# A change to a kernel

A Trainium2 kernel in raw Bass. Each change is traced through the code before it is run; then its result is given, and at the end why.

## The inputs

From the reference program:

~~~python
D_MODEL = 1024
BATCH = 1
SEQ = 256
DEPTH = 2
CHUNK = 64
Q_BLOCK = 128
FOX_HEADS = 4
FOX_HEAD_DIM = 64
SB_HEADS = 4
SB_HEAD_DIM = 64
GDN_HEADS = 4
GDN_KEY_DIM = 128
GDN_VAL_DIM = 128
CONV_WIDTH = 4
FOX_W = FOX_HEADS * FOX_HEAD_DIM
SB_W = SB_HEADS * SB_HEAD_DIM
GDN_KW = GDN_HEADS * GDN_KEY_DIM
GDN_VW = GDN_HEADS * GDN_VAL_DIM
MIX_W = FOX_W + SB_W + GDN_VW
N_BRANCH = 3
FFN_HIDDEN = 2816
N_SUBLAYERS = 3
IN_SIZES = (FOX_W, FOX_W, FOX_W, FOX_HEADS,
            SB_W, SB_W, SB_W,
            2 * GDN_KW + GDN_VW, GDN_HEADS, GDN_HEADS,
            GDN_VW,
            N_BRANCH * D_MODEL)
IN_COLS = sum(IN_SIZES)
DEEPNORM_ALPHA = (2.0 * DEPTH) ** 0.25
DEEPNORM_BETA = (8.0 * DEPTH) ** -0.25
LN_EPS = 1e-5
RMS_EPS = 1e-6
kernel_name = 'hybrid_fox_sb_gdn_macaron_deepnorm'
_drawn_inputs = setup_inputs
def setup_inputs(seed: int = 0) -> dict:
    key = jax.random.key(seed)
    ks = jax.random.split(key, 20)
    f32 = jnp.float32
    def nrm(k, shape, s):
        return jax.random.normal(k, shape, f32) * s
    x = nrm(ks[0], (BATCH, SEQ, D_MODEL), 1.0)
    c = nrm(ks[1], (BATCH, D_MODEL), 1.0)
    w_ada = nrm(ks[2], (DEPTH, D_MODEL, N_SUBLAYERS * 3 * D_MODEL), 0.2 * D_MODEL ** -0.5)
    b_ada = nrm(ks[3], (DEPTH, N_SUBLAYERS * 3 * D_MODEL), 0.02)
    ln_g = 1.0 + nrm(ks[4], (DEPTH, N_SUBLAYERS, D_MODEL), 0.02)
    ln_b = nrm(ks[5], (DEPTH, N_SUBLAYERS, D_MODEL), 0.02)
    ffn_w_up = nrm(ks[6], (DEPTH, 2, D_MODEL, 2 * FFN_HIDDEN), D_MODEL ** -0.5)
    ffn_w_down = nrm(ks[7], (DEPTH, 2, FFN_HIDDEN, D_MODEL), DEEPNORM_BETA * FFN_HIDDEN ** -0.5)
    w_in = nrm(ks[8], (DEPTH, D_MODEL, IN_COLS), D_MODEL ** -0.5)
    b_forget = jax.random.uniform(ks[9], (DEPTH, FOX_HEADS), f32, 1.0, 5.0)
    conv_w = nrm(ks[10], (DEPTH, CONV_WIDTH, 2 * GDN_KW + GDN_VW), CONV_WIDTH ** -0.5)
    gdn_a_log = jnp.log(jax.random.uniform(ks[11], (DEPTH, GDN_HEADS), f32, 1.0, 16.0))
    dt = jnp.exp(jax.random.uniform(ks[12], (DEPTH, GDN_HEADS), f32, math.log(1e-3), math.log(1e-1)))
    gdn_dt_bias = dt + jnp.log(-jnp.expm1(-dt))
    gdn_norm_g = 1.0 + nrm(ks[13], (DEPTH, GDN_VAL_DIM), 0.02)
    w_branch = jnp.concatenate([nrm(ks[14], (DEPTH, FOX_W, D_MODEL), FOX_W ** -0.5),
                                nrm(ks[15], (DEPTH, SB_W, D_MODEL), SB_W ** -0.5),
                                nrm(ks[16], (DEPTH, GDN_VW, D_MODEL), GDN_VW ** -0.5)], axis=1)
    w_o = nrm(ks[17], (DEPTH, D_MODEL, D_MODEL), DEEPNORM_BETA * D_MODEL ** -0.5)
    return {'x': x, 'c': c, 'w_ada': w_ada, 'b_ada': b_ada, 'ln_g': ln_g, 'ln_b': ln_b,
            'ffn_w_up': ffn_w_up, 'ffn_w_down': ffn_w_down, 'w_in': w_in, 'b_forget': b_forget,
            'conv_w': conv_w, 'gdn_a_log': gdn_a_log, 'gdn_dt_bias': gdn_dt_bias,
            'gdn_norm_g': gdn_norm_g, 'w_branch': w_branch, 'w_o': w_o}
def setup_inputs(seed=0):
    import zlib
    import numpy as np
    out = dict(_drawn_inputs(seed))
    spreads = {}
    factors = {'b_ada': 3.203, 'gdn_norm_g': 8.0}
    for name, (base, spread) in spreads.items():
        noise = np.random.default_rng([zlib.crc32(name.encode()), seed]).standard_normal(out[name].shape)
        drawn = base * np.exp(spread * noise) if base else spread * noise
        out[name] = __import__('jax').numpy.asarray(drawn.astype(out[name].dtype))
    for name, factor in factors.items():
        out[name] = (out[name] * factor).astype(out[name].dtype)
    return out
~~~

## The kernel

This version passes the check below. Parts that the changes do not touch are left out, as marked.

~~~python
import math
from contextlib import ExitStack
import concourse.bass as bass
from concourse import mybir
F32 = mybir.dt.float32
F32R = mybir.dt.float32r
ALU = mybir.AluOpType
ACT = mybir.ActivationFunctionType
AX = mybir.AxisListType
ds = bass.ds
P = 128
BIG = 1.0e30
LN_EPS = 1e-5
RMS_EPS = 1e-6
PER = {
    "prm_in": 64, "ln_rows": 96, "ln_rstd": 6, "ln_var": 6,
# ... lines 17 to 23 stand in the diff
    "yb_mm": 9, "o1_mm": 1, "o_T": 1, "merged_T": 2, "act_lo": 22, "act": 44, "mod_a": 6, "mod_cols": 3,
    "h_lo": 24, "w_lo": 204, "ln_gy": 12, "ln_sum": 12,
    "ln_bn": 12, "ln_mv": 6, "ln_x": 12, "convw": 1, "pad": 1, "sp_arg": 4, "sp_abs": 1, "sp": 1,
    "lg": 4, "beta1": 1, "beta": 1, "cum_mm": 1, "ccol": 1, "dec_arg": 1, "fox_b": 2, "nrm_c": 5,
    "fox_s": 2, "fox_max": 2, "fox_neg": 2, "fox_rec": 2, "fox_p": 2, "sb_z": 2, "sb_abs": 1, "sb_sp": 1,
    "sb_arg": 1, "g_em": 2, "g_a": 2, "g_mats": 2, "x_tmp": 4, "x_set": 2, "inv_x": 14,
    "ats": 10, "vnew": 3, "o_raw": 1, "o_lo": 2, "ggn": 1, "rhs1": 1,
    "q_s": 1, "y_ev": 12, "o_pre": 2, "o_ms": 2, "o_pw": 2, "o_gated": 2, "merged1": 4, "merged": 4, "m_lo": 2, "x_affine": 6,
}
OFF = {
    "w_used": 4, "ln_xt": 4, "mod_mm": 8, "act_lo": 2, "act": 2, "mod_a": 4,
    "mod_cols": 4, "h_f32": 8, "h_hi": 8, "h_lo": 8,
}
ONCE = ["col_tr", "col_red", "rows_in", "x_in", "first_row", "cols_T", "cols", "sc_ready", "pro", "ada", "gate_row", "gate_bc", "ada_in0",
        "ada_in1", "acc_row", "clr", "raw_in0", "raw_in1", "raw_in2", "raw_in3", "raw_in4", "early_mm",
        *(f"pro_in{u}" for u in range(6))]
def trunk(nc, x_in, c_in, w_ada, b_ada, ln_g, ln_b, w_up, w_down, w_in, b_forget, conv_w,
          a_log, dt_bias, norm_g, w_branch, w_o, out):
    _, SEQ, D = x_in.shape
    DEPTH = w_in.shape[0]
    HID = w_down.shape[2]
    TAPS = conv_w.shape[1]
    NT = SEQ // P
    KD = D // P
    KH = HID // P
    CW = 256
    NCH = HID // CW
    HEADS = 4
    DH = 64
    FOX_W = SB_W = HEADS * DH
    GW = HEADS * P
    PLACE = [0, 2, 1, 3]
    SCALE = DH ** -0.5
# ... lines 57 to 89 left out
    LEVELS = 6
# ... lines 91 to 111 left out
    with ctx:
# ... lines 113 to 125 left out
        ident = sb("ident", [P, P])
# ... lines 127 to 131 left out
        lev_t = sb("lev_t", [P, LEVELS, 64])
# ... lines 133 to 188 left out
        dec = sb("dec", [P, HEADS])
# ... lines 190 to 208 left out
        pt = ctx.enter_context(nc.psum_tensor("pt", [P, 4, 512], F32))
# ... lines 210 to 216 left out
        S = {name: ctx.enter_context(nc.semaphore("s_" + name)) for name in
             [*sorted(PER), *ONCE, "fills", "masks", "masks_done", "out"]}
        def counter(l):
            def at(name, k=1):
                return k if l is None else l * PER.get(name, 0) + (OFF.get(name, 0) + k)
# ... lines 222 to 224 left out
        def _(sp):
            def pair(dst, src, name):
# ... lines 227 to 249 left out
            for l in range(DEPTH):
# ... lines 251 to 258 left out
                def rows(w, u, r0):
                    free(u)
                    d = w_view(slot(u), 2)
                    pair([d[:, 0, :], d[:, 1, :]],
                         [w[l:l + 1, r0 + k * P:r0 + (k + 1) * P, :].rearrange("a p c -> (a p) c")
                          for k in (0, 1)], f"raw_in{slot(u)}")
                def up_unit(f, u, j, ui):
# ... lines 266 to 270 left out
                    pair([d[:, :, 0:CW], d[:, :, CW:2 * CW]], src, f"raw_in{slot(u)}")
# ... lines 272 to 278 left out
                def two(u, w, c0, c1):
# ... lines 280 to 282 left out
                    pair([d[:, :, 0:256], d[:, :, 256:512]], [r[:, :, c0:c0 + 256], r[:, :, c1:c1 + 256]],
                         f"raw_in{slot(u)}")
                def mixer():
# ... lines 286 to 288 left out
                    def chunk_unit(k, ui):
# ... lines 290 to 293 left out
                        else:
# ... lines 295 to 297 left out
                            pair([d[:, :, 0:4], d[:, :, 4:12]],
# ... lines 299 to 319 left out
            for t in range(NT):
                for n in (0, 1):
                    c = slice(n * 512, (n + 1) * 512)
# ... lines 323 to 326 left out
        def _(pool):
            pool.memset(ident[:, :], 0.0).then_inc(S["fills"], 1)
            pool.wait_ge(S["fills"], 1)
            pool.affine_select(out=ident[:, :], in_=ident[:, :], pattern=[[-1, P]], compare_op=ALU.not_equal, fill=1.0,
                               base=0, channel_multiplier=1).then_inc(S["masks"], 1)
            lev_w = aw[:, 0:(LEVELS + 1) * P].rearrange("p (v c) -> p v c", c=P)
            lev1_w = lev_w[:, LEVELS, :]
# ... lines 334 to 351 left out
            for lv in range(LEVELS):
                s = 1 << lv
                v = lev_w[:, lv, :].rearrange("p (b u r) -> p b u r", u=2, r=s)[:, :, 1, :]
# ... lines 355 to 357 left out
            pool.wait_ge(S["fills"], 9 + LEVELS)
            for lv in range(LEVELS):
                s = 1 << lv
                nb = P // (2 * s)
                v = lev_w[:, lv, :].rearrange("p (b u r) -> p b u r", u=2, r=s)[:, :, 1, :]
# ... lines 363 to 370 left out
            for b in (0, 1):
                r = slice(64 * b, 64 * b + 64)
                pool.tensor_copy(lev_t[r, :, :], lev_w[r, 0:LEVELS, r]).then_inc(S["fills"], 1)
                pool.tensor_copy(lev1[r, :], lev1_w[r, r]).then_inc(S["fills"], 1)
                pool.tensor_copy(ident2[r, :], ident[r, r]).then_inc(S["fills"], 1)
                pool.wait_ge(S["fills"], 12 + LEVELS + 3 * b)
# ... lines 377 to 391 left out
            for l in range(DEPTH):
# ... lines 393 to 410 left out
                def ln_rows(stage):
                    la, sa = divmod(stage, 3)
                    dst = last_rows if stage == STAGES - 1 else lnw
                    for n, src in enumerate((ln_g, ln_b)):
# ... lines 415 to 419 left out
                def o_pow():
                    for t in range(NT):
                        c = slice(4 * t, 4 * t + 4)
# ... lines 423 to 452 left out
        GD = {"x": 0, "xt": 1, "at": 2, "ats": 3, "m": 4, "it": 5}
        def gd(t, name):
            k = GD[name]
            return att[:, k, :] if t == 0 else scr[:, k * 512:(k + 1) * 512]
# ... lines 457 to 460 left out
        Q_M1 = [39 + 2 * lv for lv in range(LEVELS)]
        @block.scalar
        def _(act):
            act.wait_ge(S["cols_T"], 1)
            act.activation(sc[:, :], pg[:, 0, 0:KD], ACT.Silu).then_inc(S["sc_ready"], 1)
            def rows_copy(q):
                act.wait_ge(S["mod_mm"], 2 * q + 1)
                act.activation(part_rows, pt[:, 2 + q % 2, :], ACT.Copy).then_inc(S["pro"], 1)
            def modulate_first(q, t):
# ... lines 470 to 477 left out
                act.activation(hhi[:, 2 * q:2 * q + 2, t * P:(t + 1) * P],
                               lnw[:, t, q * QW:(q + 1) * QW].rearrange("p (k s) -> p k s", k=2),
                               ACT.Copy).then_inc(S["h_hi"], 1)
            def modulate(at, k, t, half):
                act.wait_ge(S["mod_cols"], at("mod_cols", k + 1))
                act.wait_ge(S["ln_xt"], at("ln_xt", 2 * (NT * k + t) + half + 1))
                for quarter in (2 * half, 2 * half + 1):
# ... lines 485 to 490 left out
                    act.activation(hhi[:, 2 * quarter:2 * quarter + 2, t * P:(t + 1) * P],
                                   lnw[:, t, quarter * 256:(quarter + 1) * 256].rearrange("p (k s) -> p k s", k=2),
                                   ACT.Copy).then_inc(S["h_hi"], 1)
            for l in range(DEPTH):
                at = counter(l)
                def split(h, size=1024):
# ... lines 497 to 501 left out
                    act.activation(hi_view(n)[:, 0:size], wraw[:, q, o:o + size], ACT.Copy).then_inc(S["w_hi"], 5 if h == 2 * U_M + 8 else 1)
# ... lines 503 to 509 left out
                def act_hi(f, c):
                    src = pt[:, c % 2, :].rearrange("p (k s) -> p k s", k=2)
                    act.wait_ge(S["act_T"], at("act_T", f * NCH + c + 1))
                    act.activation(athi[:, 2 * c:2 * c + 2, :], src, ACT.Copy).then_inc(S["act_hi"], 1)
                def gate_out(stage):
# ... lines 515 to 517 left out
                    act.activation(gate_row[:, :], pt[:, 2, 0:256], ACT.Copy).then_inc(S["gate_row"], 1)
# ... lines 519 to 576 left out
                def evac(k):
# ... lines 578 to 580 left out
                    if k in CONV_CH:
# ... lines 582 to 585 left out
                        ins = act.activation(pre_conv(j)[:, :, 4:260], two.rearrange("p b (c s) -> p (b c) s", c=2), ACT.Copy)
                    elif k == K_GG:
                        ins = act.activation(ggs[:, :, :], two, ACT.Silu)
                    elif k == K_P:
                        ins = act.activation(scr[:, 3840:4096], pg[:, b, 0:SEQ], ACT.Copy)
                    elif k == K_FV:
                        ins = act.activation(val, two, ACT.Copy)
                    elif k in (K_F, K_S):
                        a = 0 if k == K_F else 2
                        ins = act.activation(att[:, a:a + 2, :], two, ACT.Copy)
# ... lines 596 to 600 left out
                def small_in():
                    act.wait_ge(S["sm_T"], at("sm_T", 1))
                    act.activation(sm[:, :, :].rearrange("p t c -> p (t c)"), pt[:, 2, 32:56], ACT.Copy).then_inc(S["sm_in"], 1)
# ... lines 604 to 606 left out
                def conv_first(j):
                    act.wait_ge(S["mix_ev"], at("mix_ev", CONV_CH[j] + 1))
                    act.wait_ge(S["convw"], at("convw", 1))
                    for c in range(4):
                        ins = act.activation(post_conv(j)[:, c, :], pre_conv(j)[:, c, 1:1 + SEQ], ACT.Copy,
                                             scale=convw[:, 4 * j + c:4 * j + c + 1])
                    ins.then_inc(S["conv0"], 1)
                def squares(a, t, bank):
# ... lines 615 to 617 left out
                    for h in range(HEADS):
                        sl = slice(h * P, (h + 1) * P)
                        ins = act.activation(sq_out[:, t * 512:(t + 1) * 512][:, sl], pt[:, bank, sl], ACT.Square, accum_out=nrm[:, a, t, h:h + 1])
                    ins.then_inc(S["cv_sq"], 1)
                def k_copy():
                    act.wait_ge(S["norm_T"], at("norm_T", 1))
                    act.activation(kn[:, :, :].rearrange("p h s -> p (h s)"), pt[:, 0, :], ACT.Copy).then_inc(S["kv"], 1)
# ... lines 625 to 632 left out
                def col_exps():
# ... lines 634 to 636 left out
                    act.activation(dec[:, :], dtmp[:, :], ACT.Exp).then_inc(S["dec"], 1)
# ... lines 638 to 647 left out
                def fox_pt():
                    act.wait_ge(S["foxp_T"], at("foxp_T", 1))
                    act.activation(scr[:, 1536:2560], pt[:, 0:2, :].rearrange("p b s -> p (b s)"), ACT.Copy).then_inc(S["fox_pt"], 1)
                    act.activation(scr[:, 2560:3072], pt[:, 2, :], ACT.Copy).then_inc(S["fox_pt"], 1)
                def fox_o():
                    act.wait_ge(S["fox_pv"], at("fox_pv", 1))
                    act.activation(ot[:, 0:2, :], pt[:, 3, :].rearrange("p (k s) -> p k s", k=2), ACT.Copy).then_inc(S["o_ab"], 1)
                def sb_exp():
                    act.wait_ge(S["sb_z"], at("sb_z", 2))
                    act.wait_ge(S["fox_pv"], at("fox_pv", 1))
                    act.activation(scr[:, 1536:3072], scr[:, 0:1536], ACT.Abs).then_inc(S["sb_abs"], 1)
                    act.wait_ge(S["sb_abs"], at("sb_abs", 1))
                    act.activation(scr[:, 1536:3072], scr[:, 1536:3072], ACT.Exp, scale=-1.0).then_inc(S["sb_e"], 1)
                def sb_ln():
                    act.wait_ge(S["sb_e"], at("sb_e", 1))
                    act.activation(scr[:, 1536:3072], scr[:, 1536:3072], ACT.Ln, bias=1.0).then_inc(S["sb_l"], 1)
                def sb_w():
                    act.wait_ge(S["sb_arg"], at("sb_arg", 1))
                    act.activation(scr[:, 0:1536], scr[:, 0:1536], ACT.Exp).then_inc(S["sb_w"], 1)
                def sb_o():
                    act.wait_ge(S["sb_pv"], at("sb_pv", 1))
                    act.activation(ot[:, 2:4, :], pt[:, 3, :].rearrange("p (k s) -> p k s", k=2), ACT.Copy).then_inc(S["o_ab"], 1)
                def decays(t):
                    act.wait_ge(S["gram_mm"], at("gram_mm", t + 1))
                    for h in range(HEADS):
                        ins = act.activation(gd(t, "ats")[:, h * P:(h + 1) * P], pt[:, 2, h * P:(h + 1) * P], ACT.Abs,
                                             scale=-1.0, bias=ccol[:, 2 + t, h:h + 1])
                    ins.then_inc(S["g_abs"], 1)
                    act.wait_ge(S["g_abs"], at("g_abs", t + 1))
                    act.activation(gd(t, "ats"), gd(t, "ats"), ACT.Exp, scale=-1.0).then_inc(S["g_exp"], 1)
                def at_copy(t):
                    act.wait_ge(S["at_T"], at("at_T", t + 1))
                    src = pt[:, 3, :].rearrange("p (h b s) -> p b h s", h=HEADS, b=2)
                    dst = gd(t, "at").rearrange("p (b h s) -> p b h s", h=HEADS, b=2)
                    act.activation(dst[0:64, :, :, :], src[0:64, :, :, :], ACT.Copy)
                    act.activation(dst[64:P, 0, :, :], src[64:P, 1, :, :], ACT.Copy).then_inc(S["at"], 1)
                def kv():
                    act.wait_ge(S["kv_T"], at("kv_T", 1))
                    act.wait_ge(S["nrm_c"], at("nrm_c", 3))
                    for t in range(NT):
                        for h in range(HEADS):
# ... lines 689 to 699 stand in the diff
                def vnew_copy(n):
                    act.wait_ge(S["vnew_mm"], at("vnew_mm", n + 1))
                    act.wait_ge(*((S["o0_mm"], at("o0_mm", 1)) if n else (S["vnew"], at("vnew", 1))))
                    act.activation(scr[:, 3072:3584], pt[:, n, :], ACT.Copy).then_inc(S["vnew"], 1)
                def state_copy():
                    act.wait_ge(S["state_mm"], at("state_mm", 1))
                    act.activation(gd(0, "x"), pt[:, 1, :], ACT.Copy).then_inc(S["state"], 1)
                def q_state():
                    act.wait_ge(S["zq_mm"], at("zq_mm", 1))
                    act.wait_ge(S["egc"], at("egc", 1))
                    for h in range(HEADS):
                        sl = slice(h * P, (h + 1) * P)
                        ins = act.activation(gd(0, "at")[:, sl], pt[:, 3, sl], ACT.Copy, scale=egc[:, h:h + 1])
                    ins.then_inc(S["q_s"], 1)
                def o_sq(t):
                    act.wait_ge(*((S["o0_mm"], at("o0_mm", 1)) if t == 0 else (S["o_raw"], at("o_raw", 1))))
                    src = pt[:, 2, :] if t == 0 else lnw[:, 1, 0:512]
                    for h in range(HEADS):
                        ins = act.activation(gd(0, ("m", "it")[t])[:, h * P:(h + 1) * P], src[:, h * P:(h + 1) * P], ACT.Square,
                                             accum_out=oss[:, 4 * t + h:4 * t + h + 1])
                    ins.then_inc(S["o_ss"], 1)
                def c_hi():
                    act.wait_ge(S["o_T"], at("o_T", 1))
                    act.activation(oab[:, 4:8, :], pt[:, 0:2, :].rearrange("p b (k s) -> p (b k) s", k=2),
                                   ACT.Copy).then_inc(S["o_hi"], 1)
                def merged_hi(t):
                    act.wait_ge(S["merged_T"], at("merged_T", t + 1))
                    act.activation(hhi[:, :, t * P:(t + 1) * P],
                                   pt[:, 2 * t:2 * t + 2, :].rearrange("p b (k s) -> p (b k) s", k=4), ACT.Copy).then_inc(S["m_hi"], 1)
                def mixer():
                    for q in range(SLOTS):
                        if q in EV_Q and q not in (4, 36):
# ... lines 732 to 808 left out
        def _(pe):
            pe.wait_ge(S["masks"], 1)
            pe.wait_ge(S["rows_in"], 32)
            pe.transpose(pg[:, 0, 0:KD], gatebc[0:8, 384:512], ident[0:8, 0:8]).then_inc(S["w_used"], 4)
            pe.transpose(pg[:, 1, 0:2 * KD], gatebc[0:16, 512:640], ident[0:16, 0:16]).then_inc(S["cols_T"], 1)
# ... lines 814 to 831 left out
            def first_x(q):
                if q >= 2:
                    pe.wait_ge(S["h_f32"], 2 * (q - 2) + 2)
                for t in range(NT):
                    for c in (0, 1):
                        ins = pe.transpose(pt[:, q % 2, t * QW + c * P:t * QW + (c + 1) * P],
                                           x[:, t, q * QW + c * P:q * QW + (c + 1) * P], ident[:, :])
# ... lines 839 to 850 left out
            def x_transposes(t, k):
                for c in range(KD):
                    if c % 4 == 0:
                        pe.wait_ge(S["ln_x"], 2 * (NT * k + t) + c // 4 + 1)
                    ins = pe.transpose(pt[:, 2 * t + c // 4, (c % 4) * P:(c % 4 + 1) * P],
                                       x[:, t, c * P:(c + 1) * P], ident[:, :])
# ... lines 857 to 864 left out
            pe.transpose(pg[:, 3, 0:48], gatebc[0:48, 0:128], ident[0:48, 0:48])
            pe.transpose(pg[:, 3, 48:96], gatebc[0:48, 128:256], ident[0:48, 0:48])
            pe.transpose(pg[:, 3, 96:192], gatebc[0:96, 256:384], ident[0:96, 0:96]).then_inc(S["cols_T"], 1)
            for l in range(DEPTH):
                at = counter(l)
                def mm3(out_ap, a, b, first, last, group=False):
                    for n, (i, j) in enumerate(((0, 0), (0, 1), (1, 0))):
# ... lines 872 to 886 left out
                def act_transposes(c):
                    for t in range(NT):
                        for k in (0, 1):
                            ins = pe.transpose(pt[:, c % 2, k * SEQ + t * P:k * SEQ + (t + 1) * P],
                                               act_t[:, t, k * P:(k + 1) * P], ident[:, :])
                    ins.then_inc(S["act_T"], 1)
                def early_chunks():
                    for h in range(2 * QUARTERS):
# ... lines 895 to 899 left out
                        for c in range(EARLY):
                            w = [v[:, :, c * CW:(c + 1) * CW] for v in (hi, lo)]
                            for t in range(NT):
# ... lines 903 to 908 left out
                                if h == 2 * QUARTERS - 1:
                                    if t == 0:
                                        ins.then_inc(S["up_mm"], 1)
                                    elif c == 0:
# ... lines 913 to 922 left out
                def first_chunk(h0, s):
                    for t in range(NT):
                        for q in range(4):
# ... lines 926 to 930 left out
                            elif q == 3:
# ... lines 932 to 1014 left out
                def chunk_half(i, half, ts=(0, 1)):
# ... lines 1016 to 1021 left out
                    elif (ui, half) == (0, 0) and k >= 2:
# ... lines 1023 to 1033 left out
                    elif k == K_P:
# ... lines 1035 to 1061 left out
                def as_row(out_ap, a, h):
                    return pe.transpose(out_ap, ccol[:, a, h:h + 1].broadcast_to((P, P)), ident[:, :])
# ... lines 1064 to 1085 left out
                def fox_T():
                    pe.wait_ge(S["fox_p"], at("fox_p", 2))
                    for h in range(HEADS):
                        o0 = pt[:, h // 2, (h % 2) * SEQ:(h % 2 + 1) * SEQ]
                        p1 = scr[:, 512 + h * SEQ:512 + (h + 1) * SEQ]
                        pe.transpose(o0[:, 0:P], scr[:, h * P:(h + 1) * P], ident[:, :])
                        pe.transpose(o0[:, P:SEQ], p1[:, 0:P], ident[:, :])
                        ins = pe.transpose(pt[:, 2, h * P:(h + 1) * P], p1[:, P:SEQ], ident[:, :])
# ... lines 1094 to 1147 left out
                def k_T():
                    pe.wait_ge(S["conv_silu"], at("conv_silu", 2))
                    pe.wait_ge(S["sb_arg"], at("sb_arg", 1))
                    for t in range(NT):
                        for h in range(HEADS):
                            ins = pe.transpose(hs(pt[:, t, :], h), kh(h, t), ident[:, :])
                    ins.then_inc(S["norm_T"], 1)
                def q_T(t, bank):
                    if t:
                        pe.wait_ge(S["at"], at("at", 2))
                    else:
                        pe.wait_ge(S["g_mats"], at("g_mats", 2))
                    for h in range(HEADS):
                        ins = pe.transpose(hs(pt[:, bank, :], h), qh(h, t), ident[:, :])
                    ins.then_inc(S["norm_T"], 1)
                def v_T():
                    pe.wait_ge(S["conv_silu"], at("conv_silu", 3))
                    pe.wait_ge(S["g_mats"], at("g_mats", 2))
                    for h in range(HEADS):
                        for t in range(NT):
                            ins = pe.transpose(hs(pt[:, 1 + t, :], h), cv[:, 2 * HEADS + h, t * P:(t + 1) * P], ident[:, :])
                    ins.then_inc(S["kv_T"], 1)
                def grams(t):
                    if t == 0:
                        pe.wait_ge(S["kv"], at("kv", 1))
                        pe.wait_ge(S["cv_sq"], at("cv_sq", 2))
                    else:
                        pe.wait_ge(S["g_mats"], at("g_mats", 1))
                    for h in range(HEADS):
                        as_row(hs(pt[:, 2, :], h), 2 + t, h)
                    for h in range(HEADS):
                        pe.matmul(hs(pt[:, 0, :], h), kh(h, t), kh(h, t), start=True, stop=True)
                    for h in range(HEADS):
                        ins = pe.matmul(hs(pt[:, 1, :], h), kh(h, t), qh(h, t), start=True, stop=True)
                    ins.then_inc(S["gram_mm"], 1)
                def a_T(t):
                    pe.wait_ge(S["g_a"], at("g_a", t + 1))
                    if t:
                        pe.wait_ge(S["at"], at("at", 1))
                    else:
                        pe.wait_ge(S["o_ab"], at("o_ab", 2))
# ... lines 1189 to 1194 stand in the diff
                            pe.wait_ge(S["kv"], at("kv", 2))
                            pe.wait_ge(S["cv_sq"], at("cv_sq", 3))
# ... lines 1197 to 1210 stand in the diff
                        pe.wait_ge(S["m1"], at("m1", 2 * (lv - 1) + t + 1))
                        if (lv, t) == (1, 1):
                            pe.wait_ge(S["cv_sq"], at("cv_sq", 4))
                        for h in range(HEADS):
                            c, ct = slice(64 * h, 64 * h + 64), slice(256 + 64 * h, 320 + 64 * h)
                            if lv == LEVELS:
# ... lines 1217 to 1229 stand in the diff
                def f2():
                    pe.wait_ge(S["vnew"], at("vnew", 1))
                    pe.wait_ge(S["inv_x"], at("inv_x", 14))
                    for h in range(HEADS):
                        ins = pe.matmul(hs(pt[:, 1, :], h), kn[:, h, :], hs(scr[:, 3584:4096], h), start=True, stop=True)
                    ins.then_inc(S["state_mm"], 1)
                    pe.wait_ge(S["vnew"], at("vnew", 2))
                    for h in range(HEADS):
                        ins = pe.matmul(hs(pt[:, 2, :], h), hs(gd(0, "it"), h), hs(scr[:, 3072:3584], h),
                                        start=True, stop=True)
                    ins.then_inc(S["o0_mm"], 1)
                def f3():
                    pe.wait_ge(S["state"], at("state", 1))
                    for h in range(HEADS):
                        pe.matmul(hs(pt[:, 0, :], h), kh(h, 1), hs(gd(0, "x"), h), start=True, stop=True)
                    for h in range(HEADS):
                        ins = pe.matmul(hs(pt[:, 3, :], h), qh(h, 1), hs(gd(0, "x"), h), start=True, stop=True)
                    ins.then_inc(S["zq_mm"], 1)
# ... lines 1248 to 1253 stand in the diff
                def f5():
                    pe.wait_ge(S["vnew"], at("vnew", 3))
                    for h in range(HEADS):
                        ins = pe.matmul(hs(pt[:, 0, :], h), hs(gd(1, "it"), h), hs(scr[:, 3072:3584], h),
                                        start=True, stop=True)
                    ins.then_inc(S["o1_mm"], 1)
                def o_T():
                    for t in range(NT):
                        pe.wait_ge(S["o_gated"], at("o_gated", t + 1))
                        for h in range(HEADS):
                            ins = pe.transpose(pt[:, h // 2, (h % 2) * SEQ + t * P:(h % 2) * SEQ + (t + 1) * P],
                                               hs(lnw[:, t, 512:1024], h), ident[:, :])
                    ins.then_inc(S["o_T"], 1)
                def merged_T(t):
                    pe.wait_ge(S["merged"], at("merged", 2 * t + 2))
                    for c in range(KD):
                        ins = pe.transpose(pt[:, 2 * t + c // 4, (c % 4) * P:(c % 4 + 1) * P],
                                           merged[:, t, c * P:(c + 1) * P], ident[:, :])
                    ins.then_inc(S["merged_T"], 1)
                def slot_work(q):
                    if q == 8:
                        small_T()
                    if q == 12:
                        cumulated()
                    if q == 13:
                        rows()
                    if q == 16:
                        fox_scores()
                    if q == 20:
                        fox_T()
                    if q == 22:
                        fox_pv()
# ... lines 1286 to 1302 left out
                    if q in Q_M1:
                        m1(Q_M1.index(q) + 1)
# ... lines 1305 to 1330 left out
                def branch_tile(br, nth, between=None):
# ... lines 1332 to 1337 left out
                    elif br == 1:
# ... lines 1339 to 1409 left out
        def _(dve):
# ... lines 1411 to 1414 left out
            dve.tensor_reduce(fold[:, :], ident[:, :].rearrange("p (q i) -> p i q", q=4), AX.X, ALU.add).then_inc(S["cols"], 1)
# ... lines 1416 to 1420 left out
            def first_cols(q):
                src = pt[:, 2 + q % 2, 0:4]
                c = slice(2 * q, 2 * q + 2)
# ... lines 1424 to 1428 left out
            def h_low_first(q, t):
                dve.wait_ge(S["h_hi"], 2 * q + t + 1)
                c = slice(2 * q, 2 * q + 2)
                dve.tensor_tensor(hlo[:, c, t * P:(t + 1) * P],
                                  lnw[:, t, q * QW:(q + 1) * QW].rearrange("p (k s) -> p k s", k=2),
                                  hhi[:, c, t * P:(t + 1) * P].bitcast(F32), ALU.subtract).then_inc(S["h_lo"], 1)
# ... lines 1435 to 1453 left out
            def h_low(at, k, t, quarter):
                c = slice(2 * quarter, 2 * quarter + 2)
                dve.wait_ge(S["h_hi"], at("h_hi", 4 * (NT * k + t) + quarter + 1))
                dve.tensor_tensor(hlo[:, c, t * P:(t + 1) * P],
                                  lnw[:, t, quarter * 256:(quarter + 1) * 256].rearrange("p (k s) -> p k s", k=2),
                                  hhi[:, c, t * P:(t + 1) * P].bitcast(F32), ALU.subtract).then_inc(S["h_lo"], 1)
            for l in range(DEPTH):
                at = counter(l)
                def split(h, size=1024):
# ... lines 1463 to 1465 left out
                    dve.tensor_tensor(lo, a, hi_view(n)[:, 0:size].bitcast(F32), ALU.subtract).then_inc(S["w_lo"], 1)
                def act_lo(f, c):
                    src = pt[:, c % 2, :].rearrange("p (k s) -> p k s", k=2)
                    dve.wait_ge(S["act_hi"], at("act_hi", f * NCH + c + 1))
                    rows = slice(2 * c, 2 * c + 2)
                    dve.tensor_tensor(atlo[:, rows, :], src, athi[:, rows, :].bitcast(F32), ALU.subtract).then_inc(S["act_lo"], 1)
# ... lines 1472 to 1475 left out
                def ada(g):
# ... lines 1477 to 1480 left out
                    elif g:
# ... lines 1482 to 1559 left out
                def norm_stage(s, u_next):
                    scale = 1.0 if s == 1 else 2.0
                    def residual(t, n):
                        c, k = slice(n * 512, (n + 1) * 512), 2 * (NT * s + t) + n + 1
# ... lines 1564 to 1581 left out
                    def normed(t):
                        dve.wait_ge(S["ln_rstd"], at("ln_rstd", NT * s + t + 1))
                        for n in (0, 1):
                            c = slice(n * 512, (n + 1) * 512)
                            dve.tensor_scalar(x[:, t, c], x[:, t, c], mv[:, t, 0:1], rstd[:, t:t + 1],
                                              ALU.subtract, ALU.mult).then_inc(S["ln_x"], 1)
                    def last_norm(t):
                        dve.wait_ge(S["ln_rows"], 32 * STAGES)
                        dve.wait_ge(S["ln_mv"], at("ln_mv", NT * s + t + 1))
                        for n in (0, 1):
                            c = slice(n * 512, (n + 1) * 512)
                            dve.scalar_tensor_tensor(out=x[:, t, c], in0=x[:, t, c], scalar=mv[:, t, 0:1], in1=last_rows[:, 0, c],
                                                     op0=ALU.subtract, op1=ALU.mult).then_inc(S["x_gain"], 1)
                        dve.wait_ge(S["ln_rstd"], at("ln_rstd", NT * s + t + 1))
                        for n in (0, 1):
                            c = slice(n * 512, (n + 1) * 512)
# ... lines 1598 to 1665 left out
                def params():
                    dve.wait_ge(S["sm_in"], at("sm_in", 1))
                    dve.wait_ge(S["prm_in"], at("prm_in", 64))
                    for t in range(NT):
                        dve.scalar_tensor_tensor(out=sp_a[:, t, 0:4], in0=sm[:, t, 0:4], scalar=-1.0,
                                                 in1=prm[:, 0:4], op0=ALU.mult, op1=ALU.subtract).then_inc(S["sp_arg"], 1)
# ... lines 1672 to 1689 left out
                def cum_columns():
# ... lines 1691 to 1693 left out
                    dve.tensor_tensor(dtmp[:, :], pt[:, 2, 16:20], ccol[:, 2, :], ALU.subtract).then_inc(S["dec_arg"], 1)
# ... lines 1695 to 1702 left out
                def fox_max():
# ... lines 1704 to 1706 left out
                    dve.scalar_tensor_tensor(out=s0, in0=pt[:, 2:4, 0:SEQ], scalar=SCALE, in1=s0,
                                             op0=ALU.mult, op1=ALU.subtract).then_inc(S["fox_s"], 1)
                    dve.scalar_tensor_tensor(out=scr[:, 512:1536], in0=pt[:, 0:2, :].rearrange("p b s -> p (b s)"),
                                             scalar=SCALE, in1=scr[:, 512:1536], op0=ALU.mult, op1=ALU.subtract).then_inc(S["fox_s"], 1)
# ... lines 1711 to 1740 left out
                def sb_arg():
                    dve.wait_ge(S["sb_cum"], at("sb_cum", 1))
                    dve.tensor_tensor(scr[:, 0:1536], scr[:, 0:1536], pt[:, 0:3, :].rearrange("p b s -> p (b s)"),
                                      ALU.subtract).then_inc(S["sb_arg"], 1)
# ... lines 1745 to 1764 left out
                def g_mats(t):
                    dve.wait_ge(S["gram_mm"], at("gram_mm", t + 1))
                    dve.wait_ge(S["g_exp"], at("g_exp", t + 1))
                    dve.wait_ge(S["nrm_c"], at("nrm_c", 3))
                    for h in range(HEADS):
                        sl = slice(h * P, (h + 1) * P)
                        ins = dve.scalar_tensor_tensor(out=gd(t, "m")[:, sl], in0=pt[:, 0, sl],
                                                       scalar=kkb[:, t, h:h + 1], in1=gd(t, "ats")[:, sl],
                                                       op0=ALU.mult, op1=ALU.mult)
                    ins.then_inc(S["g_a"], 1)
                    dve.tensor_tensor(hv(gd(t, "it")), hv(gd(t, "ats")), bc(incl_t[:, :]), ALU.mult).then_inc(S["g_em"], 1)
                    dve.wait_ge(S["g_em"], at("g_em", t + 1))
                    dve.tensor_tensor(gd(t, "it"), gd(t, "it"), pt[:, 1, :], ALU.mult).then_inc(S["g_mats"], 1)
                def half_heads(a):
                    return a[:, 0:256].rearrange("p (h s) -> p h s", h=HEADS)
                def bch(m):
                    return m.unsqueeze(1).broadcast_to((P, HEADS, 64))
                def inv_start(t):
                    x_, xt, ats, a_t = [half_heads(a) for a in (gd(t, "x"), gd(t, "x")[:, 256:512], gd(t, "ats"), gd(t, "at"))]
                    a = hv(gd(t, "m"))
                    dve.wait_ge(S["g_a"], at("g_a", t + 1))
                    dve.wait_ge(S["g_em"], at("g_em", t + 1))
                    for r in (slice(0, 64), slice(64, P)):
                        ins = dve.tensor_tensor(ats[r, :, :], a[r, :, r], bch(lev1[:, :])[r, :, :], ALU.mult)
                    ins.then_inc(S["x_tmp"], 1)
                    dve.wait_ge(S["x_tmp"], at("x_tmp", 2 * t + 1))
                    dve.tensor_tensor(x_, bch(ident2[:, :]), ats, ALU.subtract).then_inc(S["x_set"], 1)
                    dve.wait_ge(S["at"], at("at", t + 1))
                    dve.wait_ge(S["x_set"], at("x_set", t + 1))
                    dve.tensor_tensor(ats, a_t, bch(lev_t[:, 0, :]), ALU.mult).then_inc(S["x_tmp"], 1)
                    dve.wait_ge(S["x_tmp"], at("x_tmp", 2 * t + 2))
                    dve.tensor_tensor(xt, bch(ident2[:, :]), ats, ALU.subtract).then_inc(S["inv_x"], 1)
                    dve.wait_ge(S["inv_x"], at("inv_x", t + 1))
                    dve.tensor_tensor(ats, a_t, bch(lev_t[:, 1, :]), ALU.mult).then_inc(S["ats"], 1)
                    dve.memset(hv(gd(t, "xt"))[64:P, :, 0:64], 0.0)
                def inv_step(lv):
                    for t in range(NT):
# ... lines 1802 to 1817 stand in the diff
                    dve.wait_ge(S["mix_ev"], at("mix_ev", K_GG + 1))
                    dve.wait_ge(S["prm_in"], at("prm_in", 64))
                    a = ggs[:, :, :].rearrange("p t (h s) -> p (t h) s", h=HEADS)
                    dve.tensor_tensor(a, a, nrmg[:, :].unsqueeze(1).broadcast_to((P, NT * HEADS, P)), ALU.mult).then_inc(S["ggn"], 1)
                def vnew_decayed():
                    dve.wait_ge(S["vnew_mm"], at("vnew_mm", 1))
                    dve.wait_ge(S["dec"], at("dec", 1))
                    for h in range(HEADS):
                        sl = slice(h * P, (h + 1) * P)
                        ins = dve.tensor_scalar(scr[:, 3584:4096][:, sl], pt[:, 0, sl], dec[:, h:h + 1], None, ALU.mult)
                    ins.then_inc(S["vnew"], 1)
                def rhs1():
                    dve.wait_ge(S["zq_mm"], at("zq_mm", 1))
                    dve.wait_ge(S["kv"], at("kv", 2))
                    for h in range(HEADS):
                        sl = slice(h * P, (h + 1) * P)
                        ins = dve.scalar_tensor_tensor(out=gd(1, "ats")[:, sl], in0=pt[:, 0, sl], scalar=zc[:, h:h + 1],
                                                       in1=vn[:, 1, h, :], op0=ALU.mult, op1=ALU.add)
                    ins.then_inc(S["rhs1"], 1)
                def o_raw():
                    dve.wait_ge(S["o1_mm"], at("o1_mm", 1))
                    dve.wait_ge(S["q_s"], at("q_s", 1))
                    dve.tensor_tensor(lnw[:, 1, 0:512], gd(0, "at"), pt[:, 0, :], ALU.add).then_inc(S["o_raw"], 1)
                def o_mean(t):
                    c = slice(4 * t, 4 * t + 4)
                    dve.wait_ge(S["o_ss"], at("o_ss", t + 1))
                    dve.wait_ge(S["nrm_c"], at("nrm_c", 5))
                    dve.tensor_tensor(oss[:, c], oss[:, c], qq[:, t, :], ALU.mult).then_inc(S["o_pre"], 1)
                    dve.wait_ge(S["o_pre"], at("o_pre", t + 1))
                    dve.tensor_scalar(oss[:, c], oss[:, c], RMS_EPS, None, ALU.add).then_inc(S["o_ms"], 1)
                def o_scale(t):
                    c = slice(4 * t, 4 * t + 4)
                    dve.wait_ge(S["o_pw"], at("o_pw", t + 1))
                    dve.tensor_tensor(ors[:, c], ors[:, c], qs[:, t, :], ALU.mult).then_inc(S["o_rs"], 1)
                def o_gate(t):
# ... lines 1853 to 1855 left out
                    for h in range(HEADS):
                        sl = slice(h * P, (h + 1) * P)
# ... lines 1858 to 1861 left out
                def ab_lo():
                    dve.wait_ge(S["o_hi"], at("o_hi", 1))
                    dve.tensor_tensor(oab[:, 0:4, :], ot[:, 0:4, :], oab[:, 4:8, :].bitcast(F32), ALU.subtract).then_inc(S["o_lo"], 1)
                def c_lo():
                    dve.wait_ge(S["o_hi"], at("o_hi", 2))
                    dve.tensor_tensor(oab[:, 0:4, :], pt[:, 0:2, :].rearrange("p b (k s) -> p (b k) s", k=2),
                                      oab[:, 4:8, :].bitcast(F32), ALU.subtract).then_inc(S["o_lo"], 1)
# ... lines 1869 to 1889 left out
                def merged_lo(t):
                    dve.wait_ge(S["m_hi"], at("m_hi", t + 1))
                    dve.tensor_tensor(hlo[:, :, t * P:(t + 1) * P],
                                      pt[:, 2 * t:2 * t + 2, :].rearrange("p b (k s) -> p (b k) s", k=4),
                                      hhi[:, :, t * P:(t + 1) * P].bitcast(F32), ALU.subtract).then_inc(S["m_lo"], 1)
# ... lines 1895 to 2008 left out
~~~

## The check

Each version is built for the chip and then run in the instruction-level simulator with its race detector on. The run must end, and the outputs must be finite and agree with the reference within bounds. A version can fail by a data race, a semaphore race, a deadlock, NaN or inf, wrong values, a read of memory that it has not written, or a refusal by the build. The simulator fills memory that was never written with NaN and refuses most reads of bytes that still belong to an earlier tile.

## Change 1, to the kernel above

~~~diff
--- before.py
+++ after.py
@@ -17,7 +17,7 @@
     "x_gain": 6, "o_rs": 2, "h_f32": 24, "h_hi": 24, "w_hi": 204, "up_silu": 44, "act_hi": 22, "mix_ev": 14, "sm_T": 1, "sm_in": 1,
     "conv0": 3, "conv": 9, "conv_silu": 3, "cv_sq": 4, "sp_exp": 1, "ea": 1, "beta_e": 1, "sp_ln": 1, "nrm_eps": 2,
     "nrm_rs": 2, "fox_exp": 2, "fox_pt": 2, "o_ab": 2, "sb_e": 1, "sb_l": 1, "sb_w": 1, "kv": 2, "egc": 1,
-    "g_abs": 2, "g_exp": 2, "dec": 1, "at": 2, "m1": 12, "state": 1, "o_hi": 2, "o_ss": 2, "m_hi": 2,
+    "g_abs": 2, "g_exp": 2, "dec": 1, "at": 2, "m1": 14, "state": 1, "o_hi": 2, "o_ss": 2, "m_hi": 2,
     "w_used": 204, "ln_xt": 12, "mod_mm": 3, "gate_mm": 3, "up_mm": 22, "act_T": 22, "y_mm": 9, "norm_T": 3,
     "rows_mm": 1, "fox_mm": 1, "foxp_T": 1, "fox_pv": 1, "sb_mm": 2, "sb_cum": 1, "sb_pv": 1, "kv_T": 1,
     "gram_mm": 2, "at_T": 2, "m1_mm": 12, "m2_mm": 12, "vnew_mm": 2, "state_mm": 1, "o0_mm": 1, "zq_mm": 1,
@@ -689,11 +689,24 @@
                             ins = act.activation(vn[:, t, h, :], pt[:, 1 + t, h * P:(h + 1) * P], ACT.Copy,
                                                  scale=kb[:, t, h:h + 1])
                     ins.then_inc(S["kv"], 1)
+                def inv_rows(t, n):
+                    r = slice(64 * n, 64 * n + 64)
+                    for e_ in (0, 1):
+                        ins = act.activation(gd(t, "xt").rearrange("p (a e s) -> p a e s", a=2, e=2)[r, :, e_, r],
+                                             pt[64 * e_:64 * e_ + 64, t, 256:512].rearrange("p (a s) -> p a s", a=2)[:, :, r], ACT.Copy)
+                    return ins
                 def m1_copy(lv):
                     for t in range(NT):
                         act.wait_ge(S["m1_mm"], at("m1_mm", 2 * lv + t + 1))
-                        r = slice(64 if lv == LEVELS - 1 else 0, P)
-                        act.activation(gd(t, "m")[r, 0:256], pt[r, t, 0:256], ACT.Copy).then_inc(S["m1"], 1)
+                        if lv == LEVELS - 1:
+                            inv_rows(t, 1)
+                            act.activation(gd(t, "m")[64:P, 0:256], pt[64:P, t, 0:256], ACT.Copy).then_inc(S["m1"], 1)
+                        else:
+                            w = 512 if lv else 256
+                            act.activation(gd(t, "m")[:, 0:w], pt[:, t, 0:w], ACT.Copy).then_inc(S["m1"], 1)
+                    if lv == LEVELS - 1:
+                        inv_rows(0, 0).then_inc(S["m1"], 1)
+                        inv_rows(1, 0).then_inc(S["m1"], 1)
                 def ab_hi():
                     act.wait_ge(S["o_ab"], at("o_ab", 2))
                     act.activation(oab[:, 4:8, :], ot[:, 0:4, :], ACT.Copy).then_inc(S["o_hi"], 1)
@@ -1189,6 +1202,8 @@
                     for h in range(HEADS):
                         ins = pe.transpose(hs(pt[:, 3, :], h), hs(gd(t, "m"), h), ident[:, :])
                     ins.then_inc(S["at_T"], 1)
+                def half_rows(a, h, n):
+                    return a[64 * (h % 2):64 * (h % 2) + 64, P * (h // 2) + 64 * n:P * (h // 2) + 64 * n + 64]
                 def m1(lv):
                     for t in range(NT):
                         if lv == 1:
@@ -1197,14 +1212,18 @@
                         pe.wait_ge(S["inv_x"], at("inv_x", 2 * (lv - 1) + 2))
                         if lv < LEVELS:
                             pe.wait_ge(S["ats"], at("ats", 2 * (lv - 1) + t + 1))
+                        if lv > 1:
+                            for pair in (slice(0, P), slice(P, 2 * P)):
+                                ins = pe.transpose(pt[:, t, 256:512][:, pair], gd(t, "x")[:, pair], ident[:, :])
                         for h in range(HEADS):
                             c = slice(64 * h, 64 * h + 64)
                             if lv == LEVELS:
                                 ins = pe.matmul(pt[64:P, t, c], gd(t, "at")[0:64, 256 + 64 * h:320 + 64 * h], gd(t, "x")[0:64, c],
                                                 start=True, stop=True)
                                 continue
-                            for r in (slice(0, 64), slice(64, P)):
-                                ins = pe.matmul(pt[r, t, c], gd(t, "ats")[r, c], gd(t, "x")[r, c], start=True, stop=True)
+                            for n, r in enumerate((slice(0, 64), slice(64, P))):
+                                out = pt[r, t, c] if lv == 1 else half_rows(pt[:, t, 0:256], h, n)
+                                ins = pe.matmul(out, gd(t, "ats")[r, c], gd(t, "x")[r, c], start=True, stop=True)
                         ins.then_inc(S["m1_mm"], 1)
                 def m2(lv):
                     for t in range(NT):
@@ -1217,13 +1236,16 @@
                                 ins = pe.matmul(pt[0:64, 2 + t, c], gd(t, "m")[64:P, c], gd(t, "xt")[64:P, h * P + 64:(h + 1) * P],
                                                 start=True, stop=True)
                                 continue
-                            for r in (slice(0, 64), slice(64, P)):
-                                pe.matmul(pt[r, 2 + t, c], gd(t, "x")[r, ct], gd(t, "m")[r, c], start=True, stop=True)
-                            for r in (slice(0, 64), slice(64, P)):
-                                ins = pe.matmul(pt[r, 2 + t, ct], gd(t, "m")[r, c], gd(t, "x")[r, ct], start=True, stop=True)
+                            for n, r in enumerate((slice(0, 64), slice(64, P))):
+                                if lv == 1:
+                                    x_t, m = gd(t, "x")[r, ct], gd(t, "m")[r, c]
+                                else:
+                                    x_t, m = half_rows(gd(t, "m")[:, 256:512], h, n), half_rows(gd(t, "m")[:, 0:256], h, n)
+                                ins = pe.matmul(pt[r, 2 + t, c], x_t, m, start=True, stop=True)
                         ins.then_inc(S["m2_mm"], 1)
                 def f1():
                     pe.wait_ge(S["inv_x"], at("inv_x", 13))
+                    pe.wait_ge(S["m1"], at("m1", 13))
                     for h in range(HEADS):
                         ins = pe.matmul(hs(pt[:, 0, :], h), hs(gd(0, "xt"), h), vn[:, 0, h, :], start=True, stop=True)
                     ins.then_inc(S["vnew_mm"], 1)
@@ -1248,6 +1270,7 @@
                 def f4():
                     pe.wait_ge(S["rhs1"], at("rhs1", 1))
                     pe.wait_ge(S["inv_x"], at("inv_x", 14))
+                    pe.wait_ge(S["m1"], at("m1", 14))
                     for h in range(HEADS):
                         ins = pe.matmul(hs(pt[:, 1, :], h), hs(gd(1, "xt"), h), hs(gd(1, "ats"), h), start=True, stop=True)
                     ins.then_inc(S["vnew_mm"], 1)
@@ -1802,16 +1825,11 @@
                         dve.wait_ge(S["m2_mm"], at("m2_mm", 2 * (lv - 1) + t + 1))
                         x_, p = gd(t, "x"), pt[:, 2 + t, :]
                         full = hv(gd(t, "xt"))
-                        if lv < LEVELS - 1:
-                            dve.tensor_tensor(x_, x_, p, ALU.subtract).then_inc(S["inv_x"], 1)
-                            dve.tensor_tensor(half_heads(gd(t, "ats")), half_heads(gd(t, "at")), bch(lev_t[:, lv + 1, :]),
-                                              ALU.mult).then_inc(S["ats"], 1)
-                        elif lv == LEVELS - 1:
-                            dve.tensor_tensor(x_[0:64, 0:256], x_[0:64, 0:256], p[0:64, 0:256], ALU.subtract)
-                            for r in (slice(0, 64), slice(64, P)):
-                                ins = dve.tensor_tensor(full[r, :, r], half_heads(x_[:, 256:512])[r, :, :],
-                                                        half_heads(p[:, 256:512])[r, :, :], ALU.subtract)
-                            ins.then_inc(S["inv_x"], 1)
+                        if lv < LEVELS:
+                            dve.tensor_tensor(x_[:, 0:256], x_[:, 0:256], p[:, 0:256], ALU.subtract).then_inc(S["inv_x"], 1)
+                            if lv < LEVELS - 1:
+                                dve.tensor_tensor(half_heads(gd(t, "ats")), half_heads(gd(t, "at")), bch(lev_t[:, lv + 1, :]),
+                                                  ALU.mult).then_inc(S["ats"], 1)
                         else:
                             dve.tensor_scalar(full[0:64, :, 64:P], half_heads(p)[0:64, :, :], -1.0, None, ALU.mult).then_inc(S["inv_x"], 1)
                 def gate_gain():
~~~

### Trace

1. The hunks in order.
 - `PER["m1"]` goes from 12 to 14.
 - ACT gains `inv_rows(t, n)`: PSUM bank t, columns 256:512, into `gd(t,"xt")`. `m1_copy` copies 512 columns for `lv` 1 to 4. At `lv` 5 it adds the row copies and two increments.
 - PE gains `half_rows`. `m1` transposes x into `pt[:, t, 256:512]` for lv > 1 and changes the output placement.
 - `m2` drops the second product (columns `ct`) and reads X^T from `gd(t,"m")[:, 256:512]`.
 - `f1` and `f4` gain waits on `m1` 13 and 14.
 - DVE `inv_step` updates only `x_[:, 0:256]` and no longer writes the diagonal of `full`.

2. Semaphore count. Six calls of `m1_copy` with two trips each give 12, then `inv_rows(0, 0)` gives 13 and `inv_rows(1, 0)` gives 14. `PER` is 14, so layer 1 starts at base 14. The `m2` waits of `2*(lv-1)+t+1` still reach at most 12. `inv_x` is 2 from `inv_start` plus 12, which is 14. `ats` is 2 plus 2 for each lv 1 to 4, which is 10. All match the constants, and only ACT increments `m1`.

3. Layout of the transpose. `gd(t,"x")[:, 0:128]` holds heads 0 and 1, with block n on partitions 64n. Its transpose puts head h on partitions 64*(h%2), with the source row as column, so block n sits at column 128*(h//2)+64n. `half_rows(a, h, n)` names exactly that. For h=3, n=1 it is partitions 64:128, columns 192:256, offset by 256 in the bank. The content is X_{3,1} transposed.

4. `m1` at lv=2. The product `ats[r,c].T @ x[r,c]` contracts over partitions 64n and lands on partitions 64*(h%2). The eight outputs tile 128 by 256 without overlap. ACT copies 512 columns, so m and X^T arrive together. `m2` contracts both on partitions 64*(h%2) and writes `pt[r, 2 + t, c]`, that is X M on rows 64n. DVE subtracts it from x. At lv=1 no transpose exists, `w` is 256, and `m2` uses the `ct` half written by `inv_start`. Values agree at the first and middle levels.

5. Is the transposed x current? `m1(lv)` waits for `inv_x` 2*(lv-1)+2, which is 4 at lv=2 and 12 at lv=6. Both tiles' updates from the previous level are finished. The stale `x[:, 256:512]` has no printed reader after lv=1.

6. Does a `start=True` matmul damage the transposes already in bank t? The Trainium skill's PSUM page says `first_mm` clears bits of the bank and not data. The outputs use columns 0:256, so the transposed bytes stay.

7. Last level. `m1(6)` transposes the final x and then writes `pt[64:P, t, c]`. `inv_rows(t, 1)` writes rows 64:128 and columns 64:128 of each head. The view has head = 2a+e_, its source is partitions 64e_, and the source columns are 128a+64. For head 3 that is a=1, e_=1, source columns 256+192 to 256+256, which step 3 names X_{3,1}^T. It precedes the `m` copy on ACT, a strict FIFO engine, and that copy's increment releases `m2(6)`, which reads `xt[64:P, h*P+64:]`. The n=0 copies then fill rows 0:64, columns 0:64. DVE fills rows 0:64, columns 64:128, and the memset covers rows 64:128, columns 0:64. The four parts make the full block, and no two writers share bytes.

8. Legality. The ACT copies read 64 partitions starting at 0 or 64 and write 64 starting at 0 or 64, fp32 from PSUM to SBUF. Nothing in the Trainium skill demands equal start partitions; its VectorE page even models outputs whose quadrant differs from the inputs'. Matmul tiles at rows and columns 0 or 64 agree with operand starts. Input partition 0:64 with output 64:P already occurs at the last level of `m1`.

9. Overwrite of `gd(t,"m")[:, 256:512]`. The old readers are `a_T`, finished before `at_T`, and `inv_start`, finished before `inv_x`. The first 512-wide copy follows `m1(2)`, which waits for `inv_x` 4. From level to level, the next copy follows an `m1_mm` that itself follows DVE's use of `m2_mm`. Closed.

10. Could row tiles collide? In `m1` at lv>1, n=0 and n=1 for h=0 come from row tiles 0 and 64 and both write partitions 0:64 of bank t. The old code kept them in different quadrants. `m2` now does the same across h into bank 2+t. The Trainium skill's PSUM page reports that such overlapping TensorE writes raise an error on silicon. The fox scores, with `DH = 64`, two heads per 128-partition plane and two heads' 256 columns per bank in `pt[:, 0:2, :]`, appear to have that shape too, but their lines are left out. All writes are on one PE queue, and the page says MATMULs complete in program order; the data order is kept. This is a hardware concern that the simulator may not model.

11. Readers of xt. `f1` waits for `inv_x` 13 and `m1` 13, so tile 0 is complete, and bank 0 is also free of `inv_rows(0, 0)`. `f4` waits for 14 in both, so tile 1 is complete. `f2` is different: it writes `pt[:, 1, :]`, including columns 256:512, which `inv_rows(1, 0)` reads. Its waits are `vnew` 1 and `inv_x` 14. Does either imply `m1` 14? `inv_x` 14 follows `m1` 12. `vnew` 1 comes from DVE after `f1`, which implies only 13. By these functions alone, the read of bank 1 is unordered.

12. Could other work close it? ACT issues `inv_rows(1, 0)` within the same `m1_copy(5)` call. The slot loop interleaves weight splits: ACT increments `w_hi`, and DVE's `split` subtracts `hi_view(n)`, which depends on it. An ACT split issued after `m1_copy(5)` and consumed by DVE before `vnew_decayed`, or by PE before `f2`, would carry the order. Those slot lists are left out. With m1 calls spread two slots apart over slots 39 to 49, such splits between the stages are likely.

13. Weighing. Algebra, counts and the full xt block hold. The riskiest new access is ACT's read of bank 1 in `inv_rows(1, 0)` against `f2`; no printed wait names it, and only the interleaved split handshakes can order it. The row-tile overlap is second. No failure is certain on every schedule, so a pass is the likelier forecast, with a data race as the main alternative.

Verdict before the run: it passes the check (chance of passing: 69 in 100).

### Result

The version failed with a data race.

~~~text
PsumBankConflict: PSUM bank conflict (core 0): PE WRITE(pt) and the earlier PE WRITE(pt) both use PSUM bank 4, partitions 0-31, and nothing orders them: the earlier instruction is PE instruction #1789 and engine PE is only synchronized with PE instructions through #1774. PSUM collision: two Tensor Engine matmuls from different row tiles (stationary operands at SBUF partitions 0 and 64, tiling mode 64x64) write the same PSUM bank quadrant (partitions 0-63 and 0-63) without ordering. The PE array runs different row tiles of one tiling mode concurrently; on trn2 this is NRT error 1004 (PSUM_COLLISION) at 4 or more fp32 columns per matmul and silently wrong sums at 1-2 columns.
Prior Instruction I-5370 :  PE Matmult out=[dt.float32@pt_set:[[2048, 64], [1, 64]]] in=[dt.float32@att_set:[[3072, 64], [1, 64]], dt.float32@att_set+1536:[[3072, 64], [1, 64]]] start_tensor_calc=True stop_tensor_calc=True tile_size=(64, 64) tile_position=(0, 0) 
Current Instruction I-5371 :  PE Matmult out=[dt.float32@pt_set+64:[[2048, 64], [1, 64]]] in=[dt.float32@att_set+196608:[[3072, 64], [1, 64]], dt.float32@att_set+198144:[[3072, 64], [1, 64]]] start_tensor_calc=True stop_tensor_calc=True tile_size=(64, 64) tile_position=(64, 0) 
~~~

## Trying a fix

Step 10 found it: I-5370 and I-5371 are `m1(2)`, t=0, h=0, n=0 and 1, row tiles 0 and 64, both into partitions 0:64 of message bank 4 (`pt` bank 0). Separate banks cure this and `m2`'s twin overlap. Step 11's `f2` lacks the `m1` 14 wait.

~~~diff
--- before.py
+++ after.py
@@ -703,6 +703,13 @@
                             act.activation(gd(t, "m")[64:P, 0:256], pt[64:P, t, 0:256], ACT.Copy).then_inc(S["m1"], 1)
                         else:
-                            w = 512 if lv else 256
-                            act.activation(gd(t, "m")[:, 0:w], pt[:, t, 0:w], ACT.Copy).then_inc(S["m1"], 1)
+                            if lv:
+                                act.activation(gd(t, "m")[:, 256:512], pt[:, t, 256:512], ACT.Copy)
+                                for n in (0, 1):
+                                    ins = act.activation(gd(t, "m")[:, 0:256].rearrange("p (a n s) -> p a n s", a=2, n=2)[:, :, n, :],
+                                                         pt[:, 2 * n + t, 0:256].rearrange("p (a n s) -> p a n s", a=2, n=2)[:, :, n, :],
+                                                         ACT.Copy)
+                            else:
+                                ins = act.activation(gd(t, "m")[:, 0:256], pt[:, t, 0:256], ACT.Copy)
+                            ins.then_inc(S["m1"], 1)
                     if lv == LEVELS - 1:
                         inv_rows(0, 0).then_inc(S["m1"], 1)
@@ -1223,5 +1230,5 @@
                                 continue
                             for n, r in enumerate((slice(0, 64), slice(64, P))):
-                                out = pt[r, t, c] if lv == 1 else half_rows(pt[:, t, 0:256], h, n)
+                                out = pt[r, t, c] if lv == 1 else half_rows(pt[:, 2 * n + t, 0:256], h, n)
                                 ins = pe.matmul(out, gd(t, "ats")[r, c], gd(t, "x")[r, c], start=True, stop=True)
                         ins.then_inc(S["m1_mm"], 1)
@@ -1242,5 +1249,6 @@
                                 else:
                                     x_t, m = half_rows(gd(t, "m")[:, 256:512], h, n), half_rows(gd(t, "m")[:, 0:256], h, n)
-                                ins = pe.matmul(pt[r, 2 + t, c], x_t, m, start=True, stop=True)
+                                bank = t if lv > 1 and h % 2 else 2 + t
+                                ins = pe.matmul(pt[r, bank, c], x_t, m, start=True, stop=True)
                         ins.then_inc(S["m2_mm"], 1)
                 def f1():
@@ -1253,4 +1261,5 @@
                     pe.wait_ge(S["vnew"], at("vnew", 1))
                     pe.wait_ge(S["inv_x"], at("inv_x", 14))
+                    pe.wait_ge(S["m1"], at("m1", 14))
                     for h in range(HEADS):
                         ins = pe.matmul(hs(pt[:, 1, :], h), kn[:, h, :], hs(scr[:, 3584:4096], h), start=True, stop=True)
@@ -1827,5 +1836,10 @@
                         full = hv(gd(t, "xt"))
                         if lv < LEVELS:
-                            dve.tensor_tensor(x_[:, 0:256], x_[:, 0:256], p[:, 0:256], ALU.subtract).then_inc(S["inv_x"], 1)
+                            for e_ in (0, 1):
+                                bank = t if lv > 1 and e_ else 2 + t
+                                xh = x_[:, 0:256].rearrange("p (a e s) -> p a e s", a=2, e=2)[:, :, e_, :]
+                                ph = pt[:, bank, 0:256].rearrange("p (a e s) -> p a e s", a=2, e=2)[:, :, e_, :]
+                                ins = dve.tensor_tensor(xh, xh, ph, ALU.subtract)
+                            ins.then_inc(S["inv_x"], 1)
                             if lv < LEVELS - 1:
                                 dve.tensor_tensor(half_heads(gd(t, "ats")), half_heads(gd(t, "at")), bch(lev_t[:, lv + 1, :]),
~~~

Within each middle-level stage every bank quadrant now receives one row tile. `m1` reuses bank 2+t only after `inv_x` for both tiles, and `m2` reuses bank t only after ACT's copy counted in `m1`. Counts stay 12, 14 and 14, and the heads keep their columns. The added `f2` wait cannot form a cycle. Left-out work in banks 2 and 3 between levels is the main risk, with the cross-partition ACT copies second. Chance of passing: 82 in 100.

The patched version passed the check.

The run confirms that with the bank split, and with the `f2` wait in place, no conflict is reported and the outputs agree; the patched version was not run on a chip. The patch cures the fault and keeps the transposes and the dropped second product. It gives up the single 512-column ACT copy, now three, and the single DVE subtraction, now two. The `f2` wait was not tested alone, so its need is not proven.

## Why change 1 failed

The deciding rule is in the message and in the Trainium skill's PSUM page: different row tiles of one tiling mode may not write one bank and quadrant together, even at disjoint columns. PE queue order alone does not keep them apart. Before the change, `pt[r, t, c]` in `m1` and the outputs on `r` in `m2` sent each row tile to its own quadrants. A chip would be harmed too: the PSUM page measured error 1004 at 4 or more fp32 columns, and each of these matmuls has 64.

The trace in hindsight. Step 10 found the pair, "both write partitions 0:64 of bank t", and the `m2` form as well, then set both aside as a hardware concern. It let MATMULs completing in program order settle the matter and supposed that the simulator "may not model" the hazard. The PSUM page says that different row tiles cannot access one bank at the same time and leaves it to software to synchronize them. The printed `half_rows` and the removed `pt[r, t, c]` were enough to forecast the failure. The comparison with the fox scores guessed at lines left out. Step 13 then ranked this certain overlap second and claimed that no failure was certain.

Steps 11 and 12 raised `f2` against `inv_rows(1, 0)` on bank 1. The failing run named only the matmul pair, so whether left-out lines ordered `f2` in that version stays open. In the patched version `f2` waits for `m1` 14, which `inv_rows(1, 0)` increments.

To carry over. When a change moves the outputs of matmuls that use row tiles, that is, contract over 64 partitions or fewer, list for each the start partition of its stationary operand, its output bank and its output quadrants. Two different row tiles of one tiling mode that write one bank and quadrant need a wait or an explicit drain between them, even at disjoint columns, or separate banks or quadrants; PE queue order does not separate them. The patched stages still reuse banks across row tiles, but with waits on ACT's copies and DVE's subtractions in between.
